# A change to a kernel

A Trainium2 kernel in raw Bass. Each change is traced through the code before it is run; then its result is given, and at the end why.

## The inputs

From the reference program:

~~~python
D_MODEL = 1024
BATCH = 1
SEQ = 256
DEPTH = 2
N_META = 16
A_HEADS = 8
A_HEAD_DIM = 64
KV_LATENT = 128
IDX_HEADS = 8
IDX_DIM = 64
TOPK_MAX = 256
Q_BLOCK = 128
R_HEADS = 4
R_QK_DIM = 64
R_V_DIM = 128
R_CHUNK = 128
ROPE_BASE = 10000.0
N_EXPERTS = 64
N_GROUPS = 8
TOP_GROUPS = 4
TOP_K = 8
D_EXPERT = 256
D_SHARED = 256
ROUTE_SCALE = 2.5
MOE_BLOCK = 128
DN_ALPHA = (2 * DEPTH) ** 0.25
DN_BETA = (8 * DEPTH) ** -0.25
EPS = 1e-6
IN_COLS = (A_HEADS * A_HEAD_DIM, KV_LATENT, IDX_HEADS * IDX_DIM, IDX_DIM, IDX_HEADS,
           R_HEADS * R_QK_DIM, R_HEADS * R_QK_DIM, R_HEADS * R_V_DIM, R_HEADS * R_V_DIM)
D_IN = sum(IN_COLS)
SPLIT_POINTS = tuple(int(v) for v in np.cumsum(IN_COLS)[:-1])
V_COL_START = SPLIT_POINTS[6]
V_COL_END = SPLIT_POINTS[7]
MIX_WIDTH = A_HEADS * A_HEAD_DIM + R_HEADS * R_V_DIM
kernel_name = "hymba_dsa_retnet_deepnorm_moe"
_drawn_inputs = setup_inputs
def setup_inputs(seed: int = 0) -> dict:
    key = jax.random.key(seed)
    ks = jax.random.split(key, 24)
    L = DEPTH
    def nrm(k, shape, scale):
        return jax.random.normal(k, shape, jnp.float32) * scale
    x = nrm(ks[0], (BATCH, SEQ, D_MODEL), 1.0)
    meta_tokens = nrm(ks[1], (N_META, D_MODEL), 1.0)
    w_in = nrm(ks[2], (L, D_MODEL, D_IN), D_MODEL ** -0.5)
    w_in = w_in.at[:, :, V_COL_START:V_COL_END].multiply(DN_BETA)
    w_uk = nrm(ks[3], (L, A_HEADS, A_HEAD_DIM, KV_LATENT), KV_LATENT ** -0.5)
    w_uv = nrm(ks[4], (L, A_HEADS, KV_LATENT, A_HEAD_DIM), KV_LATENT ** -0.5 * DN_BETA)
    kv_norm_w = 1.0 + nrm(ks[5], (L, KV_LATENT), 0.02)
    ret_norm_w = 1.0 + nrm(ks[6], (L, R_HEADS * R_V_DIM), 0.02)
    w_o = nrm(ks[7], (L, MIX_WIDTH, D_MODEL), MIX_WIDTH ** -0.5 * DN_BETA)
    ln1_g = 1.0 + nrm(ks[8], (L, D_MODEL), 0.02)
    ln1_b = nrm(ks[9], (L, D_MODEL), 0.02)
    w_router = nrm(ks[10], (L, D_MODEL, N_EXPERTS), D_MODEL ** -0.5)
    router_bias = nrm(ks[11], (L, N_EXPERTS), 0.01)
    w_gate = nrm(ks[12], (L, N_EXPERTS, D_MODEL, D_EXPERT), D_MODEL ** -0.5)
    w_up = nrm(ks[13], (L, N_EXPERTS, D_MODEL, D_EXPERT), D_MODEL ** -0.5)
    w_down = nrm(ks[14], (L, N_EXPERTS, D_EXPERT, D_MODEL), D_EXPERT ** -0.5 * DN_BETA)
    ws_gate = nrm(ks[15], (L, D_MODEL, D_SHARED), D_MODEL ** -0.5)
    ws_up = nrm(ks[16], (L, D_MODEL, D_SHARED), D_MODEL ** -0.5)
    ws_down = nrm(ks[17], (L, D_SHARED, D_MODEL), D_SHARED ** -0.5 * DN_BETA)
    ln2_g = 1.0 + nrm(ks[18], (L, D_MODEL), 0.02)
    ln2_b = nrm(ks[19], (L, D_MODEL), 0.02)
    return {"x": x, "meta_tokens": meta_tokens, "w_in": w_in, "w_uk": w_uk, "w_uv": w_uv,
            "kv_norm_w": kv_norm_w, "ret_norm_w": ret_norm_w, "w_o": w_o,
            "ln1_g": ln1_g, "ln1_b": ln1_b, "w_router": w_router, "router_bias": router_bias,
            "w_gate": w_gate, "w_up": w_up, "w_down": w_down,
            "ws_gate": ws_gate, "ws_up": ws_up, "ws_down": ws_down,
            "ln2_g": ln2_g, "ln2_b": ln2_b}
def setup_inputs(seed=0):
    import zlib
    import numpy as np
    out = dict(_drawn_inputs(seed))
    spreads = {}
    factors = {'kv_norm_w': 8.0, 'ret_norm_w': 3.068}
    for name, (base, spread) in spreads.items():
        noise = np.random.default_rng([zlib.crc32(name.encode()), seed]).standard_normal(out[name].shape)
        drawn = base * np.exp(spread * noise) if base else spread * noise
        out[name] = __import__('jax').numpy.asarray(drawn.astype(out[name].dtype))
    for name, factor in factors.items():
        out[name] = (out[name] * factor).astype(out[name].dtype)
    return out
~~~

## The kernel

This version passes the check below. Parts that the changes do not touch are left out, as marked.

~~~python
from contextlib import ExitStack
import numpy as np
import concourse.bass as bass
from concourse import mybir
F32 = mybir.dt.float32
I32 = mybir.dt.int32
ALU = mybir.AluOpType
ACT = mybir.ActivationFunctionType
AX = mybir.AxisListType.X
D = 1024
SEQ = 256
DEPTH = 2
# ... lines 13 to 18 left out
E, GROUPS, TOP_GROUPS = 64, 8, 4
F = 256
EPS = 1e-6
ALPHA = (2 * DEPTH) ** 0.25
ROUTE_SCALE = 2.5
KC = D // 128
# ... lines 25 to 29 left out
PAIRS = E // 2
LOADS = [[11] * 6 + [10] * 3, [11] * 5 + [10] * 4 + [1]]
TENTH = 9
def place(l, at, part):
    n = 3 * at + part
# ... lines 35 to 55 left out
        for name in names:
            at += 1
            t[name] = at
        tables.append(t)
    return tables
def with_meta(l, names, meta):
    return names + ([meta] if l == 0 else [])
PROJ_ORDER = [["v1", "v2", "v0", "ki", "ckv", "qi0", "qi1", "qi2", "qi3", "qa0", "qa1", "qa2", "qa3",
               "qk1", "qk2", "qk0"] + with_meta(l, ["g1", "g2"], "g0") for l in range(DEPTH)]
ON_DVE = ("ki", "qi1", "qi3")
PROJ = tally(PROJ_ORDER)
PROJ_ACT = tally([[n for n in row if n not in ON_DVE] for row in PROJ_ORDER])
PROJ_DVE = tally([[n for n in row if n in ON_DVE] for row in PROJ_ORDER])
PROJ_BANK = {"v1": 6, "v2": 5, "v0": 2, "ki": 3, "ckv": 4, "qi0": 0, "qi1": 1, "qi2": 2, "qi3": 3, "qa0": 0, "qa1": 1,
             "qa2": 2, "qa3": 3, "qk1": 0, "qk2": 1, "qk0": 0, "g1": 1, "g2": 0, "g0": 1}
FILL = [{2: ("qk2", 0, 4), 4: ("qk2", 4, 8), 6: ("qk0", 0, 8), 8: ("g1", 0, 4), 10: ("g1", 4, 8), 12: ("g2", 0, 4),
         14: ("g2", 4, 8)} for l in range(DEPTH)]
FILL[0][16] = ("g0", 0, 8)
EVENTS = ["start", (0, 0), (0, 1), (1, 0)]
TURN_ORDER = {"start": [1, 2, 0], (0, 0): [0, 1, 2], (0, 1): [1, 2, 0], (1, 0): [1, 2]}
TURN_BANKS = {"start": {1: (5, 7), 2: (0, 1), 0: (7,)}, (0, 1): {1: (5, 7), 2: (0, 1), 0: (7,)},
              (0, 0): {0: (6,), 1: (4, 5), 2: (2, 3)}, (1, 0): {1: (4, 5), 2: (2, 3)}}
TURNED = dict(zip(EVENTS, tally([[(n, half) for n in TURN_ORDER[e] for half in range(1 if n == 0 else 2)] for e in EVENTS])))
FEATURE_ACT = dict(zip(EVENTS, tally([[n for n in TURN_ORDER[e] if n for _ in range(1 if e == "start" else 4)]
                                      for e in EVENTS])))
FEATURE_DVE = dict(zip(EVENTS, tally([TURN_ORDER[e] for e in EVENTS])))
NORMS = [(0, 0), (0, 1), (1, 0), (1, 1)]
NORM_ORDER = dict(TURN_ORDER)
NORM_ORDER[(1, 1)] = [1, 2]
NORM = dict(zip(NORMS, tally([NORM_ORDER[i] for i in NORMS])))
NORM_HALF = dict(zip(NORMS[:3], tally([[n for n in NORM_ORDER[i] if n] for i in NORMS[:3]])))
HALVES = [[(1, 0), (1, 1), (2, 0), (2, 1)]] * DEPTH
MIXED = tally([([(0, 0)] if l == 0 else []) + HALVES[l] for l in range(DEPTH)])
SUM_ORDER = [HALVES[l] + ([(0, 0)] if l == 0 else []) for l in range(DEPTH)]
SUMMED = tally(SUM_ORDER)
OUT_BANKS = [(7,), (2, 3), (0, 1)]
SUM_BANKS = [(4,), (0, 1), (2, 3)]
EXTRA_SUMS = [EXTRA * len(row) for row in SUM_ORDER]
SCORED = [3, 5]
SHARED = tally([[1, 2] + ([0] if l == 0 else []) for l in range(DEPTH)])
RET_ORDER = [[1, 2, 0], [1, 2]]
RET = tally(RET_ORDER)
RET_ALL = [RET[l][RET_ORDER[l][-1]] for l in range(DEPTH)]
RET_BANK = {1: 4, 2: 5, 0: 6}
SCORE_BANK = [4, 5, 2, 3]
OUT_A_BANK = [0, 1, 7, 0]
ROT_BANK = {1: 2, 2: 3, 0: 6}
DEC = 256 + 128
JOBS = [with_meta(0, [], (0, None)) + [(2, h) for h in range(8)] + [(1, h) for h in range(8)],
        [(2, h) for h in range(8)] + [(1, h) for h in range(8)]]
JOB_BASE = [0, 17]
LATENT = [[(0, [0])] + [(g + 1, list(range(1 + 4 * g, 5 + 4 * g))) for g in range(4)],
          [(g + 1, list(range(4 * g, 4 * g + 4))) for g in range(4)]]
LATENT_BASE = [0, 5]
CONSTS = [("ident", 128), ("ones", 128), ("alpha", 128), ("cos", 96), ("sin", 96), ("decay", 4 * DEC), ("decay0", T),
          ("causal", 144 + 272), ("causal0", 16), ("iota_t", T), ("tri", 64), ("quarter", 1), ("gate_at", PAIRS)]
N_CONST = sum(n for _, n in CONSTS)
TENTH_AT = 384
def shape_constants():
    p = np.arange(128)
    c = {"ident": np.eye(128), "ones": np.ones((128, 128)), "alpha": ALPHA * np.eye(128)}
    half = R_QK // 2
    inv = (np.float32(10000.0) ** (-np.arange(half, dtype=np.float32) / np.float32(half))).astype(np.float32)
    cos, sin = np.zeros((128, 3, half)), np.zeros((128, 3, half))
    for n, (t0, w) in enumerate(CHUNKS):
        ang = ((t0 + p).astype(np.float32)[:, None] * inv).astype(np.float32).astype(np.float64)
        cos[:, n], sin[:, n] = np.cos(ang), np.sin(ang)
    c["cos"], c["sin"] = cos.reshape(128, -1), sin.reshape(128, -1)
    log_g = np.log1p(-np.exp(np.linspace(np.log(1.0 / 32), np.log(1.0 / 512), R_HEADS)))
    ahead = np.arange(T)[None, :] - p[:, None]
    fall = [np.where(ahead >= 0, np.exp(np.maximum(ahead, 0) * g) * R_QK ** -0.5, 0.0) for g in log_g]
    c["decay"] = np.concatenate([f[:, cols] for f in fall for cols in (slice(0, 256), slice(0, 128))], axis=1)
    c["decay0"] = np.concatenate([np.where(np.arange(32)[:, None] < META, f[0:32], 0.0) for f in fall], axis=0)
    c["causal"] = np.concatenate([np.where(np.arange(KEYS[n])[None, :] <= CHUNKS[n][0] + p[:, None], 0.0, NEG)
# ... lines 130 to 133 left out
    c["gate_at"] = E * FAR + 2 * np.arange(PAIRS)[None, :] + (p // 64)[:, None]
    c["quarter"] = (4 * FAR + p // 32)[:, None]
    return np.concatenate([np.asarray(c[n], np.float64) for n, _ in CONSTS], axis=1).astype(np.float32)
def decoder_kernel(nc, a, out):
    ctx = ExitStack()
    with ctx:
# ... lines 140 to 143 left out
        def per_layer(name):
            return [sem(f"{name}_{l}") for l in range(DEPTH)]
        bank = [ctx.enter_context(nc.psum_tensor(f"bank{i}", [128, 512], F32)) for i in range(8)]
        ln_gT = sb("ln_gT", [128, 2, DEPTH, KC])
        ln_bT = sb("ln_bT", [128, 2, DEPTH, KC])
# ... lines 149 to 214 left out
        mo = carve([("xg", XG_ROOM), ("xgT", 2 * 1024), ("slot7", 2048), ("selg", 2 * T), ("left", T),
# ... lines 216 to 219 left out
        mo.update({name: region[:, at:at + n] for name, at, n in
                   (("y", 12360, 2 * 1024), ("hsT", 14536, 2 * T), ("list", 15080, CAP), ("idf", 15144, PAIRS), ("gsel", 15176, 2))})
        HIDDEN_AT = 4096
        mo.update({name: arena[:, HIDDEN_AT + j * F:HIDDEN_AT + (j + 1) * F] for j, name in enumerate(("sg", "ha", "h", "h2"))})
# ... lines 224 to 236 left out
        xgT = mo["xgT"].rearrange("p (b k s) -> p b k s", b=2, k=KC)
# ... lines 238 to 243 left out
        hidden = [mo["hid0"], mo["selg"][:, 0:F], mo["selg"][:, F:2 * F]]
        hsT = mo["hsT"].rearrange("p (j t) -> p j t", j=2)
        BEST_AT = 7472 + 192 + T + 2 * 192
        gate_up = {1: mo["hsT"][:, 0:2 * F], 2: region[:, BEST_AT:BEST_AT + 2 * F]}
        wsd = mx["lat"][:, 0:2048].rearrange("p (j n) -> p j n", j=2)
        wsgu = region[:, XG_ROOM:XG_ROOM + 4096].rearrange("p (k n) -> p k n", k=KC)
        rank_i = sb("rank_i", [128, 5 * PAIRS], I32)
# ... lines 251 to 359 left out
        gates_used = per_layer("gates_used")
        gu_done = per_layer("gu_done")
        ht_done = per_layer("ht_done")
        y_done = per_layer("y_done")
        scattered = per_layer("scattered")
        sig_ready = per_layer("sig_ready")
        y_ready = per_layer("y_ready")
        selg_ready = per_layer("selg_ready")
        ha_ready = per_layer("ha_ready")
        h_ready = per_layer("h_ready")
        xt_ready = per_layer("xt_ready")
# ... lines 371 to 400 left out
        def _(sp):
            def load_in(l, s, k0=0, k1=KC, arrived=None):
                src = w_in_v[l:l + 1, :, k0:k1, IN_COLS[s][0]:IN_COLS[s][1]].rearrange("l p k n -> (l p) k n")
                sp.dma_start(in_slot(s)[:, k0:k1, :], src).then_inc(arrived or w_in_in[s], 16)
# ... lines 405 to 411 left out
            def load_part(l, p, at, part, freed=None, user=None):
                s = place(l, at, part)[0]
                if freed is not None:
                    used, per = ((gates_used[l], 1), (gu_done[l], 1), (y_done[l], 2))[part if user is None else user]
                    sp.wait_ge(used, per * freed)
                src = (gate_v, up_v, down_v)[part][bass.ds(l * PAIRS + p, 1)].rearrange("o p e n -> (o p) e n")
# ... lines 418 to 422 left out
            def load_tenth_half(l, e):
                src = gate_v[bass.ds(l * PAIRS + 3, 1)].rearrange("o p e n -> (o p) e n")
                sp.dma_start(slot(TENTH)[e], src[:, e, :]).then_inc(slot_in[TENTH], 16)
            def load_next_in(l, rounds, skipped=False):
                for s in range(6):
                    used, per = ((gates_used[l - 1], 1), (gu_done[l - 1], 1), (y_done[l - 1], 2))[s % 3]
                    sp.wait_ge(used, per * (rounds * PAIRS + PAIRS - 1 + s // 3))
# ... lines 430 to 449 left out
            for l in range(DEPTH):
# ... lines 451 to 468 left out
                sp.dma_start(wsgu[:, :, 0:F], wsg_v[l:l + 1].rearrange("l p (k n) -> (l p) k n", k=KC)).then_inc(ws_gate_up_in, 16)
                sp.dma_start(wsgu[:, :, F:2 * F], wsu_v[l:l + 1].rearrange("l p (k n) -> (l p) k n", k=KC)).then_inc(ws_gate_up_in, 16)
# ... lines 471 to 495 left out
                def load_shifted(r):
                    for n in range(10, 19):
                        load_part(l, n // 3, n // 3, n % 3, r * PAIRS + (n - 10) // 3 + 1, user=(n - 10) % 3)
                    for n in range(19, 27):
                        load_part(l, n // 3, n // 3, n % 3, r * PAIRS + n // 3 - 2)
                def load_pairs(r):
                    if l == 1:
                        load_shifted(r)
                    with sp.Fori(3 if l else 1, PAIRS // 3) as i:
                        for group in range(3):
                            for part in range(3):
                                load_part(l, i * 3 + group, (9 if l else 3) + group, part, r * PAIRS + i * 3 + group - 2)
                    for p in range(PAIRS - 2, PAIRS):
                        for part in range(3):
                            load_part(l, p, p, part, r * PAIRS + p - 2)
                load_pairs(0)
                with sp.If(most > CAP):
                    with sp.Fori(1, ROUNDS) as r:
                        for p in range(3):
                            for part in range(3):
                                load_part(l, p, p, part, r * PAIRS)
                        if l == 1:
                            load_part(l, 3, 3, 0, r * PAIRS)
                        load_pairs(r)
                    if l + 1 < DEPTH:
                        load_next_in(l + 1, EXTRA)
                if l + 1 < DEPTH:
# ... lines 523 to 530 left out
        def _(pe):
            ident = k["ident"]
            mm = pe.matmul
# ... lines 534 to 551 left out
                pe.wait_ge(hT_dve, FEATURE_DVE[event][n])
            own = ident[0:64, 0:64].rearrange("p (q e) -> p e q", e=2)
            def turn_list_half(half):
                for e in range(2):
                    b = 2 * e + half
                    last = mm(bank[7][:, PAIRS * (b + 1):PAIRS * (b + 2)], mo["quads"][0:64, 128 * half:128 * half + 128],
                              own[:, e, :], start=True, stop=True)
                return last
            def turn_list_rest():
                for e in range(2):
                    mm(bank[7][64 * e:64 * e + 64, 0:PAIRS], mo["list"][0:64, :], own[:, e, :], start=True, stop=True)
                return turn_list_half(1)
            def turn_lists(l, r):
                hold_here(pe, quads_ready[l], r + 2)
                turn_list_half(0)
                turn_list_rest().then_inc(list_turned[l], 1)
            def scatter(l, u, n, half, stop=False):
                if n == 0:
                    for q, o in enumerate(meta_quads(SUM_BANKS[0][0], 256)):
                        last = mm(o, selg[:, u, 0:META], y_sb[:, u, q * 256:(q + 1) * 256], start=False, stop=stop,
                                  skip_group_check=True)
                else:
                    t0, w = CHUNKS[n]
                    last = mm(bank[SUM_BANKS[n][half]][0:w, :], selg[:, u, t0:t0 + w], y_sb[:, u, half * 512:(half + 1) * 512],
                              start=False, stop=stop, skip_group_check=True)
                return last
            h_split = mo["h"].rearrange("p (f j) -> p j f", j=2)
            def round_(l, r, shared_piece=None):
                def pair(p, u, at, i=0, opens=False):
                    def arrived(part):
                        s, turn = place(l, at, part)
                        if s == TENTH:
                            pe.wait_ge(slot_in[s], r * 32 + 32)
                        else:
# ... lines 586 to 597 stand in the diff
                        for kk in range(KC):
                            for e in range(2):
                                last = mm(bank[5][64 * e:64 * e + 64, part * F:(part + 1) * F],
                                          xgT[:, u, kk, 64 * e:64 * e + 64], w[e][:, kk, :],
# ... lines 602 to 614 stand in the diff
                    pe.wait_ge(h_ready[l], r * 32 + p + 1)
                    for j in range(2):
# ... lines 617 to 623 stand in the diff
                    w = arrived(2).rearrange("p e (j n) -> p e j n", j=2)
                    for half in range(2):
                        for j in range(2):
                            for e in range(2):
                                last = mm(bank[6 + half][64 * e:64 * e + 64, :],
                                          mo["h2"][:, j * 128 + 64 * e:j * 128 + 64 * e + 64],
                                          w[:, e, j, half * 512:(half + 1) * 512], start=(j == 0), stop=(j == 1))
                        last.then_inc(y_done[l], 1)
                def six_pairs(i, lead=0):
                    for at in range(2, 8):
                        pair((i + lead) * 6 + at, at % 2, 6 * lead + at, i)
                pair(0, 0, 0, opens=True)
                pair(1, 1, 1)
                if l:
                    six_pairs(0)
                with pe.Fori(0, PAIRS // 6 - 1 - l) as i:
                    six_pairs(i, l)
                six_pairs(PAIRS // 6 - 1 - l, l)
            def last_sums(l, r, done):
                pe.wait_ge(selg_ready[l], r * 32 + 32)
                for at, (n, half) in enumerate(SUM_ORDER[l]):
                    if at < 2:
                        pe.wait_ge(y_ready[l], r * 64 + 63 + at)
                    scatter(l, 1, n, half, stop=True).then_inc(done, 1)
            def close_sums(l, done, value):
                hold_here(pe, done, value)
                pe.sem_inc(scattered[l], 1)
            def layer(l):
                before = "start" if l == 0 else (l - 1, 1)
                lo = FIRST[l]
                def evacuated(name):
                    if name in ON_DVE:
                        pe.wait_ge(proj_dve, PROJ_DVE[l][name])
                    else:
                        pe.wait_ge(proj_act, PROJ_ACT[l][name])
                def project_tokens(name, k0=0, k1=KC):
# ... lines 660 to 662 left out
                    for kk in range(k0, k1):
                        if name == "v1" and kk == 4:
                            pe.wait_ge(v_rest_in, l * 16 + 16)
                            pe.wait_ge(hT_dve, FEATURE_DVE[before][1])
                        elif name == "v1" and kk < 4 and (l or kk == 0):
                            pe.wait_ge(hT_act, FEATURE_ACT[before][1] - (3 - kk if l else 0))
                        if n:
                            last = mm(bank[b][0:w, :], hT[:, kk, t0:t0 + w], in_slot(s)[:, kk, :], start=(kk == 0), stop=(kk == KC - 1))
                        else:
                            for q, o in enumerate(meta_quads(b, 128, 32)):
                                last = mm(o, hT[:, kk, 0:32], in_slot(s)[:, kk, q * 128:(q + 1) * 128],
                                          start=(kk == 0), stop=(kk == KC - 1))
                    if k1 == KC:
                        last.then_inc(proj_done, 1)
                def project_features(name, s, at, width, t0):
                    for kk in range(KC):
                        last = mm(bank[PROJ_BANK[name]][0:width, 0:T - t0], in_slot(s)[:, kk, at:at + width], hT[:, kk, t0:T],
                                  start=(kk == 0), stop=(kk == KC - 1))
# ... lines 681 to 715 left out
                def index_scores(n, first, h0=0, h1=I_HEADS):
                    t0, w = CHUNKS[n]
                    for h in range(h0, h1):
# ... lines 719 to 734 left out
                        mm(bank[4 + m % 4][:, 0:KEYS[n]], qiT[r:r + 64, h // 2, t0:t0 + w], keys[r:r + 64, 0:KEYS[n]],
# ... lines 736 to 745 left out
                for h in range(A_HEADS):
# ... lines 747 to 753 left out
                    mm(bank[4 + h % 4][:, 0:T - lo], wuk[r:r + 64, h // 2, :], qaT[r:r + 64, h // 2, lo:T],
# ... lines 755 to 758 left out
                def logits(m):
# ... lines 760 to 768 left out
                    mm(bank[2 + m % 2][:, 0:KEYS[n]], q, ckvT[:, 0:KEYS[n]], start=True, stop=True).then_inc(logits_done, 1)
# ... lines 770 to 778 left out
                def out_latent(at, group, members):
# ... lines 780 to 783 left out
                    for j in range(n + 1):
                        w = CHUNKS[j][1]
                        last = mm(bank[7 - group % 2][:, 0:cols], ckv[0:w, j, :], pT[0:w, group % 2, j, 0:cols],
# ... lines 787 to 823 left out
                for h in range(R_HEADS):
                    r, c = 64 * (h % 2), h // 2
                    last = mm(bank[RET_BANK[0]][32 * h:32 * h + 32, 0:T - lo], qkT[r:r + 64, 2 + c, 0:32], qkT[r:r + 64, c, lo:T],
# ... lines 827 to 829 left out
                for c in range(2):
                    for q0, k0, at, w in ((16, 16, 0, 256), (144, 144, 256, 128)):
                        for e in range(2):
                            r, b = 64 * e, SCORE_BANK[2 * c + e]
                            last = mm(bank[b][:, at:at + w], qkT[r:r + 64, 2 + c, k0:k0 + 128], qkT[r:r + 64, c, q0:T],
# ... lines 835 to 839 left out
                for h in range(A_HEADS):
# ... lines 841 to 843 left out
                    last = mm(bank[OUT_A_BANK[h // 2]][r:r + 64, 0:T - lo], wuv[:, h, :], latT[:, h, lo:T], start=True, stop=True)
                    if h % 2:
                        last.then_inc(out_a_done, 1)
                def ret_values(n):
                    t0, w = CHUNKS[n]
                    b = bank[RET_BANK[n]]
                    if n == 0:
                        for h in range(R_HEADS):
                            rows = slice(32 * h, 32 * h + 32)
                            last = mm(b[rows, 0:128], decayed0[rows, 0:32], v_tok[rows, 0, h * 128:(h + 1) * 128], start=True, stop=True)
                    else:
                        hold_here(pe, ret_decayed, l * 5 + 1 + n)
                        mm(b[:, :], decayed0[:, t0 - lo:t0 - lo + 128], v_tok[:, 0, :], start=True, stop=False, skip_group_check=True)
                        for h in range(R_HEADS):
                            vs = slice(h * 128, (h + 1) * 128)
                            hold_here(pe, ret_decayed, l * 5 + 2 + h)
                            last = mm(b[:, vs], decayed[:, h, (n - 1) * 128:n * 128], v_tok[:, 1, vs], start=False, stop=(n == 1),
                                      skip_group_check=True)
                            if n == 2:
                                last = mm(b[:, vs], decayed[:, h, 256:384], v_tok[:, 2, vs], start=False, stop=True,
# ... lines 864 to 876 left out
                def project_out(n, half, kks):
                    t0, w = CHUNKS[n]
                    for kk in kks:
                        wo = ring[:, 1 + kk // 4, :].rearrange("p (k n) -> p k n", k=4)
                        if n == 0:
                            for q, o in enumerate(meta_quads(OUT_BANKS[0][0], 256)):
                                last = mm(o, mixT[kk][:, 0:w], wo[:, kk % 4, q * 256:(q + 1) * 256],
                                          start=(kk == 0), stop=(kk == KC - 1))
                        else:
                            last = mm(bank[OUT_BANKS[n][half]][0:w, :], mixT[kk][:, t0:t0 + w],
                                      wo[:, kk % 4, half * 512:(half + 1) * 512], start=(kk == 0), stop=(kk == KC - 1))
# ... lines 888 to 908 left out
                def router(t0, t1):
                    for kk in range(KC):
                        last = mm(bank[4][0:E, t0:t1], wr3[:, kk, :], hT[:, kk, t0:t1], start=(kk == 0), stop=(kk == KC - 1))
                    last.then_inc(router_sums, 1)
                def turn_scores(ns, part):
                    pe.wait_ge(router_copied, l * 2 + part + 1)
# ... lines 915 to 918 left out
                def shared(n, k0=0, k1=KC):
                    t0, w = CHUNKS[n]
                    for kk in range(k0, k1):
                        if n:
                            last = mm(bank[7 - n][0:w, :], hT[:, kk, t0:t0 + w], wsgu[:, kk, :], start=(kk == 0), stop=(kk == KC - 1))
                        else:
                            for q in range(4):
                                last = mm(bank[7][32 * q:32 * q + META, 256:384], hT[:, kk, 0:META],
                                          wsgu[:, kk, q * 128:(q + 1) * 128], start=(kk == 0), stop=(kk == KC - 1))
# ... lines 928 to 957 left out
                for n in QUERIES[l]:
                    last = mm(bank[4][:, 448:512], k["ones"][0:CHUNKS[n][1], :], ch[0:CHUNKS[n][1], n, :],
# ... lines 960 to 964 left out
                def open_sums(n, halves=(0, 1)):
                    t0, w = CHUNKS[n]
                    if n == 0:
                        for q, o in enumerate(meta_quads(SUM_BANKS[0][0], 256)):
                            last = mm(o, k["alpha"][0:w, 0:w], h_tok[0:w, 0, q * 256:(q + 1) * 256], start=True, stop=False,
                                      skip_group_check=True)
                    else:
                        for half in halves:
                            b = SUM_BANKS[n][half]
                            last = mm(bank[b][:, :], k["alpha"], h_tok[:, n, half * 512:(half + 1) * 512], start=True, stop=False,
                                      skip_group_check=True)
                    return last
                def shared_down(n, pieces):
                    t0, w = CHUNKS[n]
                    pe.wait_ge(shared_ready, SHARED[l][n])
                    for at in pieces:
# ... lines 981 to 985 left out
                        for o, c0, cols in parts:
                            last = mm(o, hsT[:, j, t0:t0 + w], wsd[:, j, c0:c0 + cols], start=False, stop=False,
# ... lines 988 to 1032 left out
                if l + 1 < DEPTH:
# ... lines 1034 to 1042 left out
            for _ in range(5):
                mm(bank[2][:, 0:128], ident, ident, start=True, stop=True)
            layer(0)
        @block.scalar
        def _(act):
            def copy(o, i, s):
                act.activation(o, i, ACT.Copy).then_inc(s, 1)
            def rows_to_features(event, n):
# ... lines 1051 to 1057 left out
                for kk in range(4):
                    act.activation(hT[:, kk, t0:t0 + w], b[:, kk * w:(kk + 1) * w], ACT.Identity,
                                   scale=ln_gT[:, ph, l, kk:kk + 1], bias=ln_bT[:, ph, l, kk:kk + 1]).then_inc(hT_act, 1)
            def normalise(l, ph, n):
                act.wait_ge(ln_shift_ready, NORM[(l, ph)][n])
                w = CHUNKS[n][1]
                scale, bias = ln_rstd[0:w, n:n + 1], ln_shift[0:w, n:n + 1]
                if n:
                    src = h_tok[:, n, 0:512] if ph == 0 else bank[SUM_BANKS[n][0]][:, :]
                    last = act.activation(xhat[ph][:, n, 0:512], src, ACT.Identity, scale=scale, bias=bias)
                elif ph == 0:
                    last = act.activation(xhat[ph][0:w, 0, :], h_tok[0:w, 0, :], ACT.Identity, scale=scale, bias=bias)
                else:
                    for q, o in enumerate(meta_quads(SUM_BANKS[0][0], 256)):
                        last = act.activation(xhat[ph][0:w, 0, q * 256:(q + 1) * 256], o, ACT.Identity, scale=scale, bias=bias)
                last.then_inc(xhat_act, 1)
            def layer_norm(l, ph, between=None):
                act.wait_ge(ln_cols_in, 64)
                order = NORM_ORDER[(l, ph)]
                for j, n in enumerate(order):
                    features_first = ph == 0 or j == 1
                    if not features_first:
                        normalise(l, ph, n)
                    if j and order[j - 1]:
                        rows_to_features((l, ph), order[j - 1])
                    if features_first:
                        normalise(l, ph, n)
                if between:
                    between()
                if order[-1]:
                    rows_to_features((l, ph), order[-1])
            def round_(l, r):
                def two_pairs(i, first=False, final=False):
                    for u in range(2):
# ... lines 1092 to 1098 stand in the diff
                        for half in range(2):
                            act.wait_ge(y_done[l], r * 64 + p * 2 + half + 1)
                            act.activation(y_sb[:, u, half * 512:(half + 1) * 512], bank[6 + half][:, :], ACT.Copy)\
                                .then_inc(y_ready[l], 1)
                two_pairs(0, first=True)
                with act.Fori(1, PAIRS // 2 - 1) as i:
                    two_pairs(i)
                two_pairs(PAIRS // 2 - 1, final=True)
            rows_to_features("start", 1)
            rows_to_features("start", 2)
            for l in range(DEPTH):
                lo = FIRST[l]
                jobs, jb = JOBS[l], JOB_BASE[l]
                def proj(name):
                    act.wait_ge(proj_done, PROJ[l][name])
                    b = bank[PROJ_BANK[name]]
                    dst = {"v": v_tok, "qk": rot, "g": gate}.get(name[:-1])
                    if dst is not None:
                        n = int(name[-1])
                        if n:
                            last = act.activation(dst[:, n, :], b[:, :], ACT.Copy)
                        elif name == "g0":
                            last = act.activation(gate[:, 0, 0:R_V], b[:, 0:R_V], ACT.Copy)
                        elif name == "v0":
                            act.wait_ge(v_zero, l + 1)
                            for q, o in enumerate(meta_quads(PROJ_BANK[name], 128, 32)):
                                last = act.activation(v_tok[32 * q:32 * q + 32, 0, q * 128:(q + 1) * 128], o, ACT.Copy)
                        else:
                            for q, o in enumerate(meta_quads(PROJ_BANK[name], 128)):
                                last = act.activation(dst[0:META, 0, q * 128:(q + 1) * 128], o, ACT.Copy)
                        last.then_inc(proj_act, 1)
                    elif name == "ckv":
                        copy(ckvF, b[:, 0:T], proj_act)
                    else:
                        copy((qiT if name[:2] == "qi" else qaT)[:, int(name[-1]), lo:T], b[:, 0:T - lo], proj_act)
                for name in ("v1", "v2", "v0", "ckv", "qi0"):
# ... lines 1135 to 1201 left out
                def gate_sigmoid(n):
# ... lines 1203 to 1206 left out
                    act.activation(sg_tmp[0:w, 0:cols], gate[0:w, n, 0:cols], ACT.Sigmoid).then_inc(gate_sig, 1)
# ... lines 1208 to 1219 left out
                def router_rows(t0, t1, part):
                    act.wait_ge(router_sums, l * 2 + part + 1)
                    copy(mo["logitT"][0:E, t0:t1], bank[4][0:E, t0:t1], router_copied)
                def scores(ns, part):
                    act.wait_ge(router_done, l * 2 + part + 1)
                    act.wait_ge(moe_clear, l + 1)
                    for n in ns:
                        w = CHUNKS[n][1]
                        act.activation(rows3["score"][0:w, n, :], bank[7][0:w, n * E:(n + 1) * E], ACT.Sigmoid).then_inc(score_ready, 1)
# ... lines 1229 to 1235 left out
                def shared_gate(n):
# ... lines 1237 to 1239 left out
                    if n:
                        act.activation(hidden[n], bank[7 - n][:, 0:F], ACT.Sigmoid)
# ... lines 1242 to 1244 left out
                    else:
                        for q in range(2):
                            last = act.activation(hidden[0][0:w, q * 128:(q + 1) * 128], bank[7][32 * q:32 * q + w, 256:384], ACT.Sigmoid)
# ... lines 1248 to 1265 left out
                if l + 1 < DEPTH:
# ... lines 1267 to 1272 left out
        def _(dve):
# ... lines 1274 to 1279 left out
            def rows_to_features(event, n):
# ... lines 1281 to 1298 left out
                for kk in range(4, KC):
                    last = dve.tensor_scalar(hT[:, kk, t0:t0 + w], src[:, kk - 4, :], ln_gT[:, ph, l, kk:kk + 1],
                                             ln_bT[:, ph, l, kk:kk + 1], ALU.mult, ALU.add)
# ... lines 1302 to 1416 left out
            list_halves = mo["list"][0:64, :].rearrange("p (h s) -> p h s", h=2)
            list_groups = mo["list"][0:64, :].rearrange("p (h g i) -> p h g i", h=2, g=8)
            ids = rank_i[:, 0:4 * PAIRS].rearrange("p (e h q) -> p e h q", e=2, h=2)
            turned_ids = bank[7][:, PAIRS:5 * PAIRS].rearrange("p (e h q) -> p e h q", e=2, h=2)
# ... lines 1421 to 1438 left out
            def read_lists(l, r, extra):
# ... lines 1440 to 1443 left out
                dve.scalar_tensor_tensor(rank_i[:, 4 * PAIRS:5 * PAIRS], bank[7][:, 0:PAIRS], -float(E), k["gate_at"], ALU.mult, ALU.add)\
                    .then_inc(ids_ready[l], 1)
                dve.tensor_scalar(mo["idf"], bank[7][:, 0:PAIRS], -1.0, None, ALU.mult).then_inc(idf_ready[l], 1)
                dve.wait_ge(idf_ready[l], r + 1)
            def round_(l, r, extra, shared_hidden=None):
                lo = FIRST[l]
                def turn_block(u, b):
                    return dve.transpose(xgT[:, u, :, 32 * b:32 * b + 32],
                                         xg[:, u, b, :].rearrange("s (p k) -> s k p", k=KC))
                def turned(q, u, arrived, first=False):
                    dve.wait_ge(gathered[u][l], r * 1280 + arrived * 80)
                    if not first:
                        dve.wait_ge(gu_done[l], r * 32 + q - 1)
                    for b in range(4):
                        last = turn_block(u, b)
                    last.then_inc(xt_ready[l], 1)
                def first_turned():
                    for half in range(2):
                        dve.wait_ge(first_rows_in[half], l * 32 + 32)
                        for e in range(2):
                            last = turn_block(0, 2 * e + half)
                    last.then_inc(xt_ready[l], 1)
                if extra:
                    hold_here(dve, gather_over[l], r)
                    make_lists(l, r)
                    repeat_lists(l, r)
                read_lists(l, r, extra)
                if shared_hidden:
                    dve.wait_ge(hid_ready, SHARED[l][2])
                    if l == 0:
                        shared_hidden()
                if shared_hidden:
                    dve.wait_ge(hid_turned, SHARED[l][2])
                else:
                    dve.wait_ge(gu_done[l], r * 32)
                if extra:
                    turned(0, 0, 0, first=True)
                else:
                    first_turned()
                def two_pairs(i, first=False, final=False):
                    for u in range(2):
                        p = i * 2 + u
                        rows_last = first and u == 0
                        if not (rows_last or (final and u == 1)):
                            turned(p + 1, 1 - u, i + 1)
                        if rows_last:
                            dve.wait_ge(first_gate_in, l * 16 + 16)
                        else:
                            dve.wait_ge(scattered[l], r * 32 + p)
                        dve.tensor_scalar(selg[:, u, lo:T], k["iota_t"][:, lo:T], mo["idf"][:, bass.ds(p, 1)],
                                          mo["gsel"][:, u:u + 1], ALU.is_equal, ALU.mult).then_inc(selg_ready[l], 1)
                        dve.wait_ge(sig_ready[l], r * 32 + p + 1)
                        dve.tensor_tensor(mo["ha"], mo["sg"], bank[5][:, 0:F], ALU.mult).then_inc(ha_ready[l], 1)
                        dve.wait_ge(gu_done[l], r * 32 + p + 1)
                        if not (first and u == 0):
                            dve.wait_ge(ht_done[l], r * 32 + p)
                        dve.wait_ge(ha_ready[l], r * 32 + p + 1)
                        dve.tensor_tensor(mo["h"], mo["ha"], bank[5][:, F:2 * F], ALU.mult).then_inc(h_ready[l], 1)
                        dve.wait_ge(ht_done[l], r * 32 + p + 1)
                        dve.tensor_copy(mo["h2"], bank[7][:, 0:F]).then_inc(ht_ready[l], 1)
                        if rows_last:
                            turned(p + 1, 1 - u, i + 1, first=True)
                two_pairs(0, first=True)
                with dve.Fori(1, PAIRS // 2 - 1) as i:
                    two_pairs(i)
                two_pairs(PAIRS // 2 - 1, final=True)
            step(dve.memset(ssq[:], 1.0))
            step(dve.memset(ret_mv[:], 1.0))
            after_steps()
            for n in (1, 2, 0):
                rows_to_features("start", n)
            for l in range(DEPTH):
                lo = FIRST[l]
                jobs, jb = JOBS[l], JOB_BASE[l]
                dve.wait_ge(proj_done, PROJ[l]["ki"])
                step(dve.tensor_copy(kdT[64:128, :], bank[3][0:64, 0:T]))
                dve.tensor_copy(kwT[0:72, :], bank[3][0:72, 0:T]).then_inc(proj_dve, 1)
                dve.wait_ge(wi_turned, l + 1)
                dve.tensor_scalar(wi[:, 1:3, :], bank[6][:, 72:216].rearrange("p (c n) -> p c n", c=2)[:, :, 64:72],
                                  I_HEADS ** -0.5, None, ALU.mult).then_inc(wi_ready, 1)
                def proj(name):
                    dve.wait_ge(proj_done, PROJ[l][name])
                    dve.tensor_copy(qiT[:, int(name[-1]), lo:T], bank[PROJ_BANK[name]][:, 0:T - lo]).then_inc(proj_dve, 1)
                dve.wait_ge(ckv_ssq, l * 3 + 3)
                dve.tensor_scalar(ckv_var[:, :], ssq[:, :], 1.0 / LAT, EPS, ALU.mult, ALU.add).then_inc(ckv_var_ready, 1)
                proj("qi1")
                dve.wait_ge(small_mix, l * 64 + 64)
                dve.wait_ge(ckv_rstd_ready, l + 1)
                for n, (t0, w) in enumerate(CHUNKS):
                    dve.scalar_tensor_tensor(ckv[0:w, n, :], bank[7][0:w, n * 128:(n + 1) * 128], ckv_rstd[0:w, n:n + 1],
# ... lines 1534 to 1632 left out
                part = {n: s3[n][:, own_chunks, :] for n in s3}
# ... lines 1634 to 1637 left out
                step(dve.tensor_tensor(part["biased"], part["score"], rbias[:, :].unsqueeze(1).to_broadcast([128, nq, E]), ALU.add))
# ... lines 1639 to 1643 left out
                step(dve.tensor_tensor(part["grp"], cubes["best2"][:, :, :, 0], cubes["best2"][:, :, :, 1], ALU.add))
                after_steps()
                other = part["grp"].unsqueeze(2).to_broadcast([128, nq, 8, 8])
                own = part["grp"].unsqueeze(3).to_broadcast([128, nq, 8, 8])
# ... lines 1648 to 1656 left out
                step(dve.tensor_reduce(part["rank"], cubes["gt"], AX, ALU.add))
                after_steps()
                step(dve.tensor_scalar(part["rank"], part["rank"], TOP_GROUPS - 0.5, NEG, ALU.is_gt, ALU.mult))
                after_steps()
                step(dve.tensor_tensor(cubes["biased"], cubes["biased"], part["rank"].unsqueeze(3).to_broadcast([128, nq, 8, 8]),
# ... lines 1662 to 1668 left out
                dve.tensor_scalar(part["chosen"], part["picked"], -2e38, None, ALU.is_le).then_inc(chosen_ready, 1)
                dve.wait_ge(chosen_ready, l + 1)
                step(dve.tensor_tensor(part["tmp"], part["score"], part["chosen"], ALU.mult))
                after_steps()
                gsum, ginv = mo["gsum"][:, own_chunks], mo["ginv"][:, own_chunks]
                step(dve.tensor_reduce(gsum, part["tmp"], AX, ALU.add))
# ... lines 1675 to 1677 left out
                dve.scalar_tensor_tensor(gates[:, own_chunks, :], part["tmp"], ROUTE_SCALE,
# ... lines 1679 to 1706 left out
                if l + 1 < DEPTH:
# ... lines 1708 to 1711 left out
        def _(pool):
# ... lines 1713 to 1745 left out
            def gather(q, b, arrived):
                at = b * PAIRS + q
                pool.indirect_dma_start(out=xg[:, q % 2, b, :], out_offset=None, in_=h_rows,
                                        in_offset=bass.IndirectOffsetOnAxis(ap=rank_i[:, at:at + 1], axis=0),
                                        bounds_check=4 * T - 1, oob_is_err=False).then_inc(arrived, 16)
            def gather_gates(q, arrived):
                at = 4 * PAIRS + q
                pool.indirect_dma_start(out=mo["gsel"][:, q % 2:q % 2 + 1], out_offset=None, in_=g_rows,
                                        in_offset=bass.IndirectOffsetOnAxis(ap=rank_i[:, at:at + 1], axis=0),
                                        bounds_check=T * E - 1, oob_is_err=False).then_inc(arrived, 16)
            def round_(l, r, extra):
                if extra:
                    hold_here(pool, ids_ready[l], r * 2 + 3)
                for q in range(PAIRS):
# ... lines 1760 to 1768 left out
                    if q >= 2:
                        hold_here(pool, xt_ready[l], r * 32 + q - 1)
                    for b in range(4):
                        gather(q, b, gathered[u][l])
                    if q >= 2:
                        hold_here(pool, selg_ready[l], r * 32 + q - 1)
# ... lines 1775 to 1787 left out
            for l in range(DEPTH):
# ... lines 1789 to 1829 left out
                if l + 1 < DEPTH:
                    load_ln(l, "ln2_g", "ln2_b")
                for n in (1, 2):
                    pool.wait_ge(shared_sig, SHARED[l][n])
                    step(pool.tensor_tensor(hidden[n], hidden[n], gate_up[n][:, 0:F], ALU.mult))
                    after_steps()
                    pool.tensor_tensor(hidden[n], hidden[n], gate_up[n][:, F:2 * F], ALU.mult).then_inc(hid_ready, 1)
# ... lines 1837 to 1844 left out
                with pool.If(most > CAP):
                    with pool.Fori(1, ROUNDS) as r:
                        round_(l, r, True)
                    hold_here(pool, gates_used[l], ROUNDS * PAIRS)
                pool.wait_ge(gates_used[l], PAIRS - 2)
                if l + 1 < DEPTH:
# ... lines 1851 to 1854 left out
                for n in NORM_ORDER[(l, 1)]:
                    rstd(l, 1, n)
                    if l + 1 == DEPTH and n == 1:
# ... lines 1858 to 1862 left out
                if l + 1 < DEPTH:
# ... lines 1864 to 1884 left out
~~~

## The check

Each version is built for the chip and then run in the instruction-level simulator with its race detector on. The run must end, and the outputs must be finite and agree with the reference within bounds. A version can fail by a data race, a semaphore race, a deadlock, NaN or inf, wrong values, a read of memory that it has not written, or a refusal by the build. The simulator fills memory that was never written with NaN and refuses most reads of bytes that still belong to an earlier tile.

## Change 1, to the kernel above

~~~diff
--- before.py
+++ after.py
@@ -586,12 +586,24 @@
                             earlier = ROUNDS * LOADS[0][s] if l else 0
                             pe.wait_ge(slot_in[s], (earlier + r * LOADS[l][s] + i * 2 + turn) * 16 + 16)
                         return slot(s)
+                    closes = l + 1 == DEPTH and isinstance(p, int) and p == PAIRS - 1
+                    def earlier_sums():
+                        pe.wait_ge(y_ready[l], r * 64 + p * 2)
+                        pe.wait_ge(selg_ready[l], r * 32 + p)
+                        if l == 0:
+                            scatter(l, 1 - u, 0, 0)
+                        scatter(l, 1 - u, 1, 0)
+                        scatter(l, 1 - u, 1, 1)
+                        scatter(l, 1 - u, 2, 0)
                     weights = arrived(0)
                     pe.wait_ge(xt_ready[l], r * 32 + p + 1)
                     if not opens:
                         pe.wait_ge(h_ready[l], r * 32 + p)
                     for part in range(2):
                         if part == 1:
+                            if closes:
+                                earlier_sums()
+                                scatter(l, 1 - u, 2, 1).then_inc(scattered[l], 1)
                             weights = arrived(1)
                         w = weights if isinstance(weights, list) else [weights[:, e, :] for e in range(2)]
                         w = [x.rearrange("p (k f) -> p k f", k=KC) for x in w]
@@ -602,13 +614,8 @@
                                           start=(kk == 0), stop=(kk == KC - 1))
                         last.then_inc((gates_used[l], gu_done[l])[part], 1)
                     if not opens:
-                        pe.wait_ge(y_ready[l], r * 64 + p * 2)
-                        pe.wait_ge(selg_ready[l], r * 32 + p)
-                        if l == 0:
-                            scatter(l, 1 - u, 0, 0)
-                        scatter(l, 1 - u, 1, 0)
-                        scatter(l, 1 - u, 1, 1)
-                        scatter(l, 1 - u, 2, 0)
+                        if not closes:
+                            earlier_sums()
                     elif shared_piece:
                         for piece in range(3):
                             shared_piece(piece)
@@ -617,7 +624,8 @@
                         last = pe.transpose(bank[7][:, j * 128:(j + 1) * 128], h_split[:, j, :], ident)
                     last.then_inc(ht_done[l], 1)
                     if not opens:
-                        scatter(l, 1 - u, 2, 1).then_inc(scattered[l], 1)
+                        if not closes:
+                            scatter(l, 1 - u, 2, 1).then_inc(scattered[l], 1)
                     elif shared_piece:
                         shared_piece(3).then_inc(scattered[l], 1)
                     pe.wait_ge(ht_ready[l], r * 32 + p + 1)
@@ -1092,7 +1100,10 @@
                         p = i * 2 + u
                         if not (first and u == 0):
                             act.wait_ge(ha_ready[l], r * 32 + p)
-                        act.wait_ge(gu_done[l], r * 32 + p + 1)
+                        if l + 1 == DEPTH and final and u == 1:
+                            act.wait_ge(gates_used[l], r * 32 + p + 1)
+                        else:
+                            act.wait_ge(gu_done[l], r * 32 + p + 1)
                         act.activation(mo["sg"], bank[5][:, 0:F], ACT.Sigmoid).then_inc(sig_ready[l], 1)
                         if not (first and u == 0):
                             act.wait_ge(scattered[l], r * 32 + p)
~~~

### Trace

1. The diff, in order.
   - PE `pair`: `closes` is defined (last layer, Python-int `p` equal to 31). `earlier_sums()` gathers the waits on `y_ready` and `selg_ready` and the scatters into banks 0 to 3.
   - PE `pair`, part loop: when `closes`, all four sums and the `scattered` increment move between the gate and up matmuls of bank 5.
   - PE `pair`, after the loop: the old sums are skipped when `closes`.
   - PE `pair`, after the transposes into bank 7: the old `scatter(l, 1 - u, 2, 1)` is skipped when `closes`.
   - ACT `two_pairs`: for the last layer, `final`, `u == 1`, the wait before `mo["sg"]` becomes `gates_used` in place of `gu_done`. The read is `bank[5][:, 0:F]`.

2. Where does `closes` hold? PAIRS is 32 and DEPTH is 2. For l=1, `six_pairs(0)` covers 2..7, the loop runs i=0..2 with lead 1 and covers 8..25, and `six_pairs(3, 1)` gives p = 24+at, so 26..31. Only the last call has an int p of 31, with at=7 and u=1. In the looped calls p is a register expression and `closes` is false. For l=0 it is false. ACT's matching case is `two_pairs(15, final=True)`, u=1, p=31, l=1. Both sides select the same pair.

3. Are the moved scatters given their data? They read `selg[:, 0]` and `y_sb[:, 0]`, which belong to p=30. For r=0 PE waits `y_ready >= 62`. ACT increments it twice per pair, so 62 means both halves of pairs 0..30 have been copied. `selg_ready >= 31` covers pairs 0..30. Both waits precede all four scatters, the last included. This closes.

4. Does the early `scattered` increment free something too soon? Pair p brings it to p+1, so the move brings it to 32 at p=31. DVE's wait at p=31 is for 31, reached by pair 30. ACT's is `scattered >= 31` at the same pair. A value of 32 is used only by a later round or after the pairs, and the increment sits on the last scatter that reads the u=0 buffers. TensorE matmuls complete in program order, by the Trainium skill's page "TensorE: Matmul & The Clock Gate". The count is unchanged and the reads have ended.

5. Could the new order make a cycle? ACT copies y of pair 30 after `y_done` 61 and 62, both raised in pair 30, before it takes up pair 31. PE's wait for 62 in pair 31 is therefore reachable. ACT's wait for `ha_ready >= 31` is met by DVE's pair 30. Its new `gates_used >= 32` is met by the gate matmuls, which precede the moved waits. DVE needs `scattered >= 31`, already met. PE's later `h_ready >= 32` needs `sig_ready`, then `ha`, then `gu_done >= 32`, all reachable. There is no cycle.

6. Do other banks lose a guard? Transposes of pair 31 write bank 7, which ACT copied as y half 1 of pair 30. The `y_ready >= 62` wait now comes earlier on the same queue and still precedes them. The scatters use banks 0 to 3 with `start=False`, and the gate and up groups use bank 5, so no start flag in bank 5 touches the running sums. The gate group has ended with `stop` at kk=7 before the sums begin. These stay sound.

7. Bank 5 with the new ACT wait. Are the gate values complete when they are read? The last gate matmul carries `.then_inc((gates_used[l], gu_done[l])[part], 1)` with part 0, so `gates_used >= 32` means that columns 0:256 are final. The value is right, and the up matmuls write only columns 256:512. Their `start=True` at kk=0 clears the bank's written bits but not its data, so the gate numbers stay readable.

8. Is the bank itself free of PE writes during that read? After the gate increment PE runs:
   - `pe.wait_ge(y_ready[l], r * 64 + p * 2)`, value 62, raised by ACT before its pair 31 sigmoid;
   - `pe.wait_ge(selg_ready[l], r * 32 + p)`, value 31, from DVE's pair 30;
   - the four scatters;
   - `arrived(1)`, whose printed wait is on a DMA semaphore;
   - the up matmuls into `bank[5][64 * e:64 * e + 64, part * F:(part + 1) * F]` with part 1.

   None of these depends on `sig_ready` 32 or `ha_ready` 32. ACT may thus be in `act.activation(mo["sg"], bank[5][:, 0:F], ACT.Sigmoid)` while PE writes the other half of bank 5. Both cover all four quadrants. The Trainium skill's PSUM page states that two engines on one bank and quadrant collide even at disjoint columns, and asks for semaphores by bank, not by address.

9. Does a later instruction have the same exposure? DVE's `dve.tensor_tensor(mo["ha"], mo["sg"], bank[5][:, 0:F], ALU.mult)` waits only for `sig_ready >= 32`. Before the change `sig_ready` 32 implied `gu_done` 32, so PE had finished bank 5. Now it implies only `gates_used` 32. DVE reaches its own `gu_done` wait after this instruction, too late for it. This is a second read unordered with the up matmuls.

10. Do the scatters separate them by time? Four 512-column matmuls lie between the gate and up parts, and a 256-element sigmoid plus one multiply may well end during them. That is spacing, not an ordering: ACT's dispatch and DVE's `selg` work are not tied to PE's progress, and PE would not hold back if either were late. In earlier pairs `gu_done` protects the first two reads, and `h_ready` keeps the next gate matmuls off until DVE is done with bank 5.

11. Other effects of the hunk. `mo["sg"]` is still protected by `ha_ready >= 31`, and `mo["ha"]` and `mo["h"]` keep their waits. SP's ring frees use unchanged `gates_used`, `gu_done` and `y_done` counts. `last_sums` still waits for 32 and 63/64. No new buffer, shape or operand appears.

12. Weighing. Values, counts and progress hold. The one fault is the missing order between PE's up matmuls and the ACT and DVE reads of bank 5 in pair 31 of the last layer. It exists on every run as an absent dependency, though byte ranges are disjoint and the scatters may hide it in time. A bank-level race report is the forecast. The remaining doubt is whether the timing alone lets it through.

Verdict before the run: it fails with a data race (chance of passing: 23 in 100).

### Result

The version failed with a data race.

~~~text
PsumBankConflict: PSUM bank conflict (core 0): Activation READ(bank5) and the earlier PE WRITE(bank5) both use PSUM bank 5, partitions 0-31, and nothing orders them: the earlier instruction is PE instruction #4133 and engine Activation is only synchronized with PE instructions through #4124.
Prior Instruction I-4168 :  PE Matmult out=[dt.float32@bank5_set+256:[[512, 64], [1, 256]]] in=[dt.float32@ring_set+12800:[[24576, 128], [1, 256]], dt.float32@arena_set+9088:[[22528, 128], [1, 64]]] start_tensor_calc=False stop_tensor_calc=False tile_size=(128, 64) tile_position=(0, 0) 
Current Instruction I-10751 : ACT Activation wait:S[gates_used_1]>=32 out=[dt.float32@arena_set+4096:[[22528, 128], [1, 256]]] in=[dt.float32@bank5_set:[[512, 128], [1, 256]], 0, 1, 0] func=ActivationFunctionType.Sigmoid  update:S[sig_ready_1]++1
~~~

## Trying a fix

Steps 8 and 9 found this: ACT's I-10751, waiting only for `gates_used_1` >= 32, reads bank 5 unordered with PE's up matmul I-4168 at `bank5_set+256`. PE must hold its up matmuls for `ha_ready` 32, which covers both the ACT read and the DVE read.

~~~diff
--- before.py
+++ after.py
@@ -605,4 +605,5 @@
                                 earlier_sums()
                                 scatter(l, 1 - u, 2, 1).then_inc(scattered[l], 1)
+                                pe.wait_ge(ha_ready[l], r * 32 + p + 1)
                             weights = arrived(1)
                         w = weights if isinstance(weights, list) else [weights[:, e, :] for e in range(2)]
~~~

DVE raises `ha_ready` to 32 after its bank 5 read, which follows `sig_ready` 32 and thus ACT's read, so both precede the up matmuls. The new wait could only deadlock if that chain needed `gu_done` 32. It needs `gates_used` 32, `ha_ready` 31 and `scattered` 31, all reached. DVE's second product still waits for `gu_done`. A left-out waiter on `scattered` is the small remaining risk. Chance of passing: 91 in 100.

The patched version passed the check.

The pass confirms that holding the up matmuls for `ha_ready` orders both bank 5 reads; the patched version was not run on a chip. The patch cures the fault. It gives up overlapping the up matmuls with the two reads and keeps the scatters' overlap. Restoring ACT's `gu_done` wait would also order them, but drops the early Sigmoid.

## Why change 1 failed

The rule, from the Trainium skill's PSUM page, is that accesses by two engines need order per bank and quadrant, even when their bytes are disjoint. Before the change, `act.wait_ge(gu_done[l], r * 32 + p + 1)` protected the Sigmoid read, and through `sig_ready` the first DVE multiply as well.

A chip is exposed too: that page says overlapping access raises `PSUM_COLLISION` and corrupts reads. The four scatters may keep the accesses apart in time, but do not guarantee it.

The trace in hindsight. The forecast was right. Steps 7 and 8 decided it: the gate count covers part 0 alone, and none of the waits before part 1 depends on the Sigmoid. Step 9's second read, the DVE multiply on bank 5, is a real exposure that the failing run did not report; the patched version orders it too, since PE waits for the count that this multiply raises. One detail of step 1 is false: `earlier_sums()` scatters into banks 0, 1 and 2, and into bank 4 in layer 0, while the scatter into bank 3 stays a separate call; the forecast does not rest on it. The result settles step 12's doubt: the check objects to the missing order although four sum matmuls stand between. The message's matmul, with neither start nor stop set, is a middle up matmul, as step 8 described. Step 8 took the wait inside `arrived(1)` from a printed line, so the deciding steps rest on no left-out code.

To carry over. When a reader's wait is moved to an earlier semaphore of a producer that goes on writing another column range, check whether the later writes fall in the same PSUM bank and quadrant, and follow every reader whose order came through the old wait.
